# A change to a kernel

A Trainium2 kernel in Tile. Each change is traced through the code before it is run; then its result is given, and at the end why.

## The inputs

From the reference program:

~~~python
D_MODEL = 2048
BATCH = 1
SEQ = 128
DEPTH = 2
DEC_BATCH = 1
DEC_SEQ = 256
PAST_LEN = 128
GRID_W = 64
BLOCK = 128
EPS = 1e-6
A_WIDTH = 2048
A_GROUPS = 16
A_GROUP_DIM = A_WIDTH // A_GROUPS
B_WIDTH = 2048
B_HEAD_DIM = 64
B_HEADS = B_WIDTH // B_HEAD_DIM
B_GROUPS = 8
B_STATE = 128
B_CONV = 5
B_CONV_CH = B_WIDTH + 2 * B_GROUPS * B_STATE
L0_IN = 2 * A_WIDTH + A_WIDTH + B_WIDTH + B_CONV_CH + 2 * B_HEADS
L0_MIX = A_WIDTH + B_WIDTH
C_HEADS = 16
C_KV_HEADS = 4
C_HEAD_DIM = 128
C_WIDTH = C_HEADS * C_HEAD_DIM
C_KV_WIDTH = C_KV_HEADS * C_HEAD_DIM
L1_IN = C_WIDTH + 2 * C_KV_WIDTH + C_WIDTH
ROPE_THETA = 10000.0
kernel_name = "hybrid_dit_gmlp_ssd_gqa_step"
~~~

The reference program's inputs, by name, type and shape:

~~~text
x_prompt: float32 [1, 128, 2048]
x_sample: float32 [1, 256, 2048]
state_l0_ssm_fwd: float32 [1, 32, 64, 128]
state_l0_ssm_bwd: float32 [1, 32, 64, 128]
cache_l1_k: float32 [1, 128, 4, 128]
cache_l1_v: float32 [1, 128, 4, 128]
c: float32 [1, 2048]
c_ctx: float32 [2048]
mod_w0: float32 [2048, 6144]
mod_b0: float32 [6144]
norm_pre0: float32 [2048]
norm_post0: float32 [2048]
l0_w_in: float32 [2048, 12352]
l0_v_gain: float32 [2048]
l0_w_s: float32 [16, 128, 128]
l0_b_s: float32 [16, 128]
l0_conv_w: float32 [5, 4096]
l0_conv_b: float32 [4096]
l0_dt_bias: float32 [2, 32]
l0_a_log: float32 [2, 32]
l0_d_skip: float32 [2, 32]
l0_ssm_norm: float32 [2048]
l0_w_out: float32 [4096, 2048]
mod_w1: float32 [2048, 6144]
mod_b1: float32 [6144]
norm_pre1: float32 [2048]
norm_post1: float32 [2048]
l1_w_in: float32 [2048, 5120]
l1_q_norm: float32 [128]
l1_k_norm: float32 [128]
l1_w_out: float32 [2048, 2048]
~~~

## The kernel

This version passes the check below. Parts that the changes do not touch are left out, as marked.

~~~python
from contextlib import ExitStack
import numpy as np
import concourse.bass as bass
import concourse.tile as tile
from concourse import mybir
F32 = mybir.dt.float32
F32R = mybir.dt.float32r
AF = mybir.ActivationFunctionType
ALU = mybir.AluOpType
AX = mybir.AxisListType
PS = bass.MemoryType.PSUM
D = 2048
P = 128
NT = 3
T = NT * P
KC = D // P
EPS = 1e-6
PADW = 2 + P + 2 + 2 * P + 2
UNIT = 1024
TCKW = dict()
MM = 5
NR = 4
NS = 3
SLACK = -1.6
ET = mybir.EngineType
EVENTS = {1: (5,), 2: (5,), 3: (5,), 4: (3, 5, 7), 5: (0, 3, 6), 6: (0, 3, 6), 7: (0, 3, 6)}
KEEP = (ET.PE, ET.Activation, ET.DVE, ET.Pool, ET.SP)
class Clock:
    def __init__(self):
        self.at = dict.fromkeys(("PE", "V", "S", "G", "SP", "DMA"), 0.0)
        self.ready, self.used = {}, {}
    @staticmethod
    def keys(ap):
        lo = ap.offset
        hi = lo + sum((n - 1) * st for st, n in list(ap.ap)[1:])
        return [(ap.name, b) for b in range(lo // 128, hi // 128 + 1)]
    def when(self, *aps, e=None):
        t = 0.0
        for ap in aps:
            for k in self.keys(ap):
                end, by = self.ready.get(k, (0.0, e))
                t = max(t, end if by == e else end + 0.12)
        return t
    def last(self, ap, e=None):
        return max([self.when(ap, e=e)] + [self.used.get(k, 0.0) for k in self.keys(ap)])
    def note(self, e, op, a, kw):
        args = list(a) + list(kw.values())
        out = kw["out"] if "out" in kw else a[0]
        outs = [out] + ([kw["accum_out"]] if "accum_out" in kw else [])
        ins = [x for x in args if hasattr(x, "offset") and not any(x is o for o in outs)]
        n = 1
        for st, m in list(out.ap)[1:]:
# ... lines 53 to 62 left out
        else:
            if e == "PE":
                c = n / 2400 if a[1].dtype == F32R else 0.11 if op == "transpose" else max(n, 64) / 600
                if out.shape[0] == 32:
                    c *= 0.27
            elif e == "V":
                c = 0.07 + n / (150 if op == "reciprocal" else 960) + 0.06 * psum
            elif e == "S":
                c = 0.1 + n / 1250
            else:
# ... lines 73 to 81 left out
    def __init__(self, engine, name, clock):
        self.engine, self.name, self.clock = engine, name, clock
    def __getattr__(self, op):
        f = getattr(self.engine, op)
        def call(*a, **kw):
            i = f(*a, **kw)
            self.clock.note(self.name, op, a, kw)
            return i
        return call
class Pairs:
    def __init__(self, pool):
        self.pool, self.tiles = pool, {}
    def add(self, j):
        if j // 2 not in self.tiles:
            self.tiles[j // 2] = self.pool.tile([P, 2, T], F32R, name=f"r{j // 2}")
    def __getitem__(self, at):
        return self.tiles[at[1] // 2][(at[0], at[1] % 2) + tuple(at[2:])]
def build(tc, A, O):
    nc = tc.nc
    clock = Clock()
    V, S, G, PE, SP = (Timed(e, n, clock) for e, n in (
        (nc.vector, "V"), (nc.scalar, "S"), (nc.gpsimd, "G"), (nc.tensor, "PE"), (nc.sync, "SP")))
    BF16 = mybir.dt.bfloat16
    with ExitStack() as ctx:
        def pool(name, bufs=1, space=None, st=ctx, **kw):
            if space is not None:
                kw["space"] = space
            return st.enter_context(tc.tile_pool(name=name, bufs=bufs, **kw))
        const = pool("const")
        raws = pool("raws", NR)
        spl = pool("spl", NS)
        acts = pool("acts")
        small = pool("small", 4)
        mm = pool("mm", MM, PS)
# ... lines 116 to 118 left out
        live = [0]
        sm_free = [0.0] * (8 - MM)
        def spawn(g):
            gens.append([g, 0.0])
        def tick():
            now = clock.at["PE"] + SLACK
            moved = False
            for e in list(gens):
                if e[1] > now:
                    continue
                try:
                    c = next(e[0])
                    e[1] = 0.0 if c is None else clock.when(*c) if isinstance(c, tuple) else clock.when(c)
                    moved = moved or c is not None
                except StopIteration:
# ... lines 134 to 136 left out
        def until(cond):
            n = 0
            while not cond():
                if not tick():
                    clock.at["PE"] += 0.2
                n += 1
                assert n < 2000
        def drain():
            until(lambda: not gens)
        def has(*f):
            return all(x in flags for x in f)
        def bank():
            until(lambda: live[0] < MM)
            live[0] += 1
            return mm.tile([P, 512], F32, name="mm")
        def free():
            live[0] -= 1
        def smt():
            until(lambda: sm_free)
            sm_free.remove(min(sm_free))
            return sm.tile([P, 512], F32, name="sm")
        def take():
            while not sm_free or min(sm_free) > clock.at["PE"] + SLACK:
                yield
            return smt()
        def give(ps):
            sm_free.append(clock.last(ps))
        plan = []
        def planned(kind, arr, idx):
            for i in idx:
                plan.append((kind, arr, i))
        state = {"dma": 0, "pre": 0, "next": 0, "ring": 0, "raws": 0}
        held = {}
        def split(r, h, l):
            S.activation(h, r, AF.Copy)
            V.tensor_sub(l, r, h.bitcast(F32))
        def loads(i):
            while state["dma"] < len(plan):
# ... lines 175 to 181 left out
                else:
# ... lines 183 to 185 left out
                    r = raws.tile([P, UNIT], F32, name="raw")
# ... lines 187 to 191 left out
        def slots(kind):
            if kind != "w":
                ks = kept[kind]
                n = len(ks) - (2 if kind == "k" else 0)
                if 0 <= n < 6:
                    if n % 3 == 0:
                        name = ("hH", "hL", "aH", "aL")[n // 3 + (2 if kind == "k" else 0)]
                        kept[kind, "buf"] = (ah["pool"] if name == "aH" else acts).tile(
# ... lines 200 to 203 left out
            h = spl.tile([P, UNIT], F32R, name="wh")
            l = spl.tile([P, UNIT], F32R, name="wl")
# ... lines 206 to 227 left out
        def unit(want="w"):
            while plan[state["next"]][0] == "m":
                advance(state["next"])
                state["next"] += 1
            i = state["next"]
            assert (plan[i][0] == "raw") == (want == "raw")
            advance(i)
            state["next"] += 1
            return held.pop(i)
        def wstat(ps, xh, xl, k0=0):
            for uu in range(k0 // 8, 2):
                _, h, l = unit()
                hv = h.rearrange("p (k c) -> p k c", k=8)
                lv = l.rearrange("p (k c) -> p k c", k=8)
                for kk in range(8):
                    k = uu * 8 + kk
                    PE.matmul(ps, hv[:, kk], xh[:, k], start=k == k0, stop=False)
                    PE.matmul(ps, hv[:, kk], xl[:, k], start=False, stop=False)
                    PE.matmul(ps, lv[:, kk], xh[:, k], start=False, stop=k == KC - 1)
                    tick()
        def xstat(pss, xh, xl, tiles=(0, 1, 2), k0=0, k1=KC, again=None):
# ... lines 249 to 267 left out
        def mixed(arr, idx, extra, every):
            for n, i in enumerate(idx):
                plan.append(("w", arr, i))
                for _ in range(int((n + 1) * every) - int(n * every)):
                    if extra:
                        plan.append(("m",) + extra.pop(0))
        planned("raw", "win0", [0])
        half = [(g, i) for g in (1, 2, 3) for i in range(4)][:sum(len(e) - 1 for e in EVENTS.values()) + 2]
        base = {1: 17, 2: 25, 3: 41}
        rest = list(half)
        def plan_half():
            g, i = rest.pop(0)
            planned("w", "win0", [base[g] + 2 * i])
# ... lines 281 to 292 left out
        def plan_group(g, b):
            for i in range(4):
                planned("w", "win0", range(b + 2 * i + ((g, i) in half), b + 2 * i + 2))
# ... lines 296 to 305 left out
        planned("a", "wout0", range(56, 64))
        hold["a"] = len(plan) + NS - 2
        planned("k", "win1", range(8))
        hold["k"] = len(plan) + NS - 2
        planned("w", "win1", range(8, 10))
        mixed("win1", range(10, 80), gate1, 0.46)
# ... lines 312 to 318 left out
        cT = const.tile([P, KC, 2], F32, name="cT")
        SP.dma_start(out=cT, in_=A["cond"])
        scol = const.tile([P, KC, 2], F32, name="scol")
        sel = const.tile([P, 2], F32, name="sel")
        vec = const.tile([P, 12, KC], F32, name="vec")
        cm = const.tile([P, 4, P], F32, name="cm")
        ident, m_le, m_ge, m_one = (cm[:, i] for i in range(4))
        npre = (vec[:, 0], vec[:, 1])
        vgain, normg = vec[:, 2], vec[:, 3]
        npost = (vec[:, 4], vec[:, 5])
        modb = (vec[:, 6:9], vec[:, 9:12])
        mgr = const.tile([P, P], F32R, name="mgr")
        mlr = const.tile([P, P], F32R, name="mlr")
        convw = const.tile([P, 32, 6], F32, name="convw")
        nhalf = const.tile([P, 4], F32, name="nhalf")
        G.memset(nhalf, -0.5)
        modA = [const.tile([P, KC, 2], F32, name=f"modA{l}") for l in range(2)]
        modB = [const.tile([P, KC, 2], F32, name=f"modB{l}") for l in range(2)]
        gcol = const.tile([P, 2, KC], F32, name="gcol")
        acc = const.tile([P, 2, 512], F32, name="acc")
        gate_d = [tc.dram_tile([32, P], F32, name=f"gate{l}") for l in range(2)]
        x1_d = tc.dram_tile([NT, P, D], F32, name="x1d")
        hH = acts.tile([P, KC, T], F32R, name="hH")
        hL = acts.tile([P, KC, T], F32R, name="hL")
        stx = ExitStack()
        px = pool("px", 1, st=stx, side="right")
        x0 = px.tile([P, NT, D], F32, name="x0")
        early = acts.tile([P, 6, UNIT], F32, name="aL")
# ... lines 347 to 351 left out
        def bc(ap, shape):
            return ap.to_broadcast(shape)
        def rstd(src, n, k=1, eps=EPS):
            t = small.tile([P, 4], F32, name="rs_t")
            r = small.tile([P, 4], F32, name="rs_r")
            V.tensor_scalar(t[:, :k], src, 1.0 / n, eps, op0=ALU.mult, op1=ALU.add)
            G.tensor_tensor(r[:, :k], t[:, :k], nhalf[:, :k], op=ALU.pow)
            return r
        def total(s):
            sr = small.tile([P, 1], F32, name="sr")
            V.tensor_reduce(sr, s, AX.X, ALU.add)
            return rstd(sr, D)
        def cols(n):
            return slice(n * 512, (n + 1) * 512)
        S.activation(scol, cT, AF.Tanh, scale=0.5)
        V.scalar_tensor_tensor(scol, scol, 1.0, cT, op0=ALU.add, op1=ALU.mult)
        V.tensor_scalar_mul(scol, scol, 0.5)
        def fold_mod(layer, j, n, sh, scl):
            b = modb[layer]
            V.tensor_tensor(modB[layer][:, j:j + n], sh, bc(b[:, 0, j:j + n].unsqueeze(2), [P, n, 2]), op=ALU.add)
            m = modA[layer][:, j:j + n]
            V.tensor_tensor(m, scl, bc(b[:, 1, j:j + n].unsqueeze(2), [P, n, 2]), op=ALU.add)
            V.scalar_tensor_tensor(m, m, 1.0, bc(npre[layer][:, j:j + n].unsqueeze(2), [P, n, 2]),
                                   op0=ALU.add, op1=ALU.mult)
        def mod_done(layer, blk):
            yield acc
            ps = yield from take()
            for c in range(2):
                for i in range(2):
                    j = 32 * (2 * c + i)
                    PE.matmul(ps[j:j + 32, 0:256], m_one[:, 0:32], acc[:, c, i * 256:(i + 1) * 256],
                              start=True, stop=True)
            flags.discard("acc")
            mr = small.tile([P, 256], F32, name="mr", bufs=1)
            S.activation(mr, ps[:, 0:256], AF.Copy)
            give(ps)
            yield mr
            ps = yield from take()
            for i in range(2):
                PE.transpose(ps[:, i * P:(i + 1) * P], mr[:, i * P:(i + 1) * P], ident)
            pv = ps[:, 0:256].rearrange("p (i c h x) -> p h i c x", i=2, c=2, h=2)[:, :, :, :, 0]
            if blk < 8:
                fold_mod(layer, 2 * blk, 2, pv[:, 0], pv[:, 1])
            else:
                for h in range(2):
                    js = slice(4 * blk - 32 + 2 * h, 4 * blk - 30 + 2 * h)
                    gv = gcol[:, :, js].rearrange("p c q -> p q c")
                    V.tensor_tensor(gv, pv[:, h], bc(modb[layer][:, 2, js].unsqueeze(2), [P, 2, 2]), op=ALU.add)
                    V.tensor_tensor(gv, gv, bc(npost[layer][:, js].unsqueeze(2), [P, 2, 2]), op=ALU.mult)
            give(ps)
            if blk == 11:
                yield gcol
                ps = yield from take()
                PE.transpose(ps[0:32, 0:P], gcol.rearrange("p c j -> p (c j)"), ident)
                g = small.tile([32, P], F32, name="mr", bufs=1)
                S.activation(g, ps[0:32, 0:P], AF.Copy)
                give(ps)
                S.dma_start(out=gate_d[layer], in_=g)
            flags.add(("mod", layer, blk))
# ... lines 411 to 423 left out
                        V.scalar_tensor_tensor(acc[:, c], rv[:, kk], s, acc[:, c], op0=ALU.mult, op1=ALU.add)
            if idx % 8 == 7:
                flags.add("acc")
                spawn(mod_done(layer, blk))
        std = ExitStack()
        pd = pool("pd", 1, st=std)
        st = ExitStack()
        p0 = pool("p0", 1, st=st)
        xT = p0.tile([P, KC, T], F32, name="xT")
        sc = p0.tile([P, KC, 32], F32, name="sc")
        strict = p0.tile([P, 2, P], F32, name="strict")
        S.dma_start(out=strict, in_=A["masks"][:, 4:6])
        V.memset(sc, 0.0)
        V.tensor_copy(sc[:, :, 0:2], scol)
        dtr = unit("raw")[0]
        dth = p0.tile([P, KC, 64], F32R, name="dth")
        dtl = p0.tile([P, KC, 64], F32R, name="dtl")
        split(dtr, dth.rearrange("p k c -> p (k c)"), dtl.rearrange("p k c -> p (k c)"))
        def x_in(t):
            x = x0[:, t]
            ss = small.tile([P, 4], F32, name="ss")
            jk = p0.tile([P, 512], BF16, name="junk")
            for q in range(4):
                S.activation(jk, x[:, cols(q)], AF.Square, accum_out=ss[:, q:q + 1])
            r = total(ss)
            V.tensor_scalar_mul(x, x, r[:, 0:1])
        def x_transpose(t):
            x = x0[:, t]
            for q in range(4):
                ps = smt()
                for i in range(4):
                    PE.transpose(ps[:, i * P:(i + 1) * P], x[:, (4 * q + i) * P:(4 * q + i + 1) * P], ident)
                S.activation(xT[:, 4 * q:4 * q + 4, t * P:(t + 1) * P],
                             ps.rearrange("p (a b) -> p a b", a=4), AF.Copy)
                give(ps)
# ... lines 459 to 461 left out
        def mod_cols(b, rb):
# ... lines 463 to 468 left out
            hb = p0.tile([P, 2, T], F32, name="hb", bufs=1)
            for i in range(2):
                j = 2 * b + i
                for c, cs in ((0, slice(0, P)), (1, slice(P, T))):
                    V.tensor_scalar(hb[:, i, cs], xT[:, j, cs], modA[0][:, j, c:c + 1], modB[0][:, j, c:c + 1],
                                    op0=ALU.mult, op1=ALU.add)
            js = slice(2 * b, 2 * b + 2)
            split(hb, hH[:, js], hL[:, js])
        def one(o, wh, wl, k, stop):
            PE.matmul(o, wh, hH[:, k], start=k == 0, stop=False)
            PE.matmul(o, wh, hL[:, k], start=False, stop=False)
            PE.matmul(o, wl, hH[:, k], start=False, stop=stop)
        def partial(b):
            _, h, l = unit()
            hv = h.rearrange("p (k i c) -> p k i c", k=2, i=4)
            lv = l.rearrange("p (k i c) -> p k i c", k=2, i=4)
            for kk in range(2):
                k = 2 * b + kk
                pend.append((one, (dt_ps[0:64, :T], dth[:, k], dtl[:, k], k, k == KC - 1)))
                for i in range(4):
                    pend.append((one, (first[i][:, :T], hv[:, kk, i], lv[:, kk, i], k, k == KC - 1)))
        part = {}
        def half_k():
            g, i = half[len(part)]
            part[g, i] = row((12, 8, 6)[g - 1] + i)
            _, h, l = unit()
            hv = h.rearrange("p (k c) -> p k c", k=8)
            lv = l.rearrange("p (k c) -> p k c", k=8)
            ps = smt()
            for k in range(8):
                pend.append((one, (ps[:, :T], hv[:, k], lv[:, k], k, k == 7)))
            pend.append((S.activation, (part[g, i], ps[:, :T], AF.Copy)))
            pend.append((give, (ps,)))
        def some(n):
            for _ in range(min(n, len(pend))):
                f, a = pend.pop(0)
                f(*a)
        rows = []
        def row(j):
            return rows[j // 2][:, j % 2]
        rb = None
        for b in range(8):
# ... lines 511 to 531 left out
            if b == 0:
                stx.close()
                pr = pool("pr", 1, st=stx, side="right")
                rows += [pr.tile([P, 2, T], F32, name=f"r{j}") for j in range(KC // 2)]
            rb = p0.tile([P, 512], F32, name="rb", bufs=1)
            S.activation(rb, ps, AF.Copy)
            give(ps)
            if b == 0:
                S.dma_start(out=convw, in_=A["convw"])
                V.tensor_copy(mgr, strict[:, 0])
                V.tensor_copy(mlr, strict[:, 1])
        some(len(pend))
        half_k()
# ... lines 545 to 551 left out
        for i in range(4):
            part[0, i] = row(2 + i)
            S.activation(part[0, i], first[i][:, :T], AF.Copy)
            free()
        st.close()
        stv = ExitStack()
        pv0 = pool("pv0", 1, st=stv, side="right")
        aH = Pairs(pr)
        aL = acts.tile([P, KC, T], F32R, name="aL")
        yb = pv0.tile([P, NT, 512], F32, name="v0")
        st = ExitStack()
        pw = pool("pw", 1, st=st)
        dtt = pd.tile([P, NT, 64], F32, name="dtt")
        da = pd.tile([P, NT, 64], F32, name="da")
        dah = pd.tile([P, NT, 64], F32R, name="dah")
        dal = pd.tile([P, NT, 64], F32R, name="dal")
        wdt = pd.tile([P, NT, 64], F32, name="wdt")
        ec = pd.tile([P, NT, 64], F32, name="ec")
        tot = pd.tile([P, NT, 64], F32, name="tot")
        dsk2 = pd.tile([P, 2, 32], F32, name="dsk2")
        dsk = pd.tile([P, 32], F32, name="dsk")
        arow = pd.tile([P, 64], F32, name="arow")
        dtb = pd.tile([64, 1], F32, name="dtb")
# ... lines 575 to 577 left out
        xpad = [pw.tile([P, PADW], F32, name=f"xpad{i}") for i in range(2)]
        for xp in xpad:
            G.memset(xp, 0.0)
        CW = PADW - 4
        def dt_gen():
            V.tensor_tensor(dsk, dsk2[:, 0], dsk2[:, 1], op=ALU.add)
            S.activation(arow, arow, AF.Exp)
            z, e, u = (pw.tile([64, T], F32, name="E", bufs=3) for _ in range(3))
            lg = pw.tile([64, T], F32, name="M", bufs=1)
            eq = pw.tile([64, T], F32, name="tmp", bufs=1)
# ... lines 588 to 616 left out
            yield da
            for n, (lo, hi) in enumerate(((mgr.bitcast(F32), mlr.bitcast(F32)), (m_le, m_ge), (m_one, m_one))):
                ps = yield from take()
                pv = ps[:, :NT * 64].rearrange("p (a b) -> p a b", a=NT)
# ... lines 621 to 625 left out
            V.tensor_scalar_mul(ec, ec, 0.5)
            V.tensor_scalar_mul(dtt, dtt, 0.25)
            flags.add("dt")
        cst = {}
        cvl = [0]
        xpl = [None, None]
        def conv_gen(g, i, ps):
            ch = (2 * g, 2 * g + 1, 16 + g, 24 + g)[i]
            xp = xpad[i % 2]
            while cvl[0] >= 2:
                yield
            cvl[0] += 1
            while xpl[i % 2] is not None:
                yield
            xpl[i % 2] = i
            for o, cs in ((2, slice(0, P)), (4 + P, slice(P, T))):
                dst = xp[:, o:o + cs.stop - cs.start]
                if g == 0:
                    G.tensor_copy(dst, part[g, i][:, cs])
                elif (g, i) in half:
                    V.tensor_tensor(dst, ps[:, cs], part[g, i][:, cs], op=ALU.add)
                else:
                    S.activation(dst, ps[:, cs], AF.Copy)
            if g > 0:
                free()
            c = pw.tile([P, CW], F32, name="cv", bufs=2)
            V.tensor_scalar(c, xp[:, 0:CW], convw[:, ch, 0:1], convw[:, ch, 5:6], op0=ALU.mult, op1=ALU.add)
            for j in range(1, 5):
                if j % 2:
                    yield c
                V.scalar_tensor_tensor(c, xp[:, j:j + CW], convw[:, ch, j:j + 1], c, op0=ALU.mult, op1=ALU.add)
            xpl[i % 2] = None
            yield c
            in_row = g % 2 == 1 and (g < 7 or i < 2)
            before = (6, i) if g == 7 and i > 1 else (5, i + 2) if g == 7 else (g - 2, i)
            while before[0] >= 0 and ("cs", *before) not in flags:
                yield
            o = row((14 if g == 7 else 12) + i) if in_row else pw.tile([P, T], F32, name=f"cs{i}", bufs=1)
            for d, cs in ((0, slice(0, P)), (2, slice(P, T))):
                S.activation(o[:, cs], c[:, cs.start + d:cs.stop + d], AF.Tanh, scale=0.5)
            for d, cs in ((0, slice(0, P)), (2, slice(P, T))):
                V.scalar_tensor_tensor(o[:, cs], o[:, cs], 1.0, c[:, cs.start + d:cs.stop + d],
                                       op0=ALU.add, op1=ALU.mult)
            cvl[0] -= 1
            cst[g, i] = o
            flags.add(("conv", g, i))
        zpt = {}
        def zs_gen(q, pss):
            yield
            while q > 0 and ("zfree", 2 * q - 1) not in flags:
                yield
            zp = pw.tile([P, NT, 512], F32, name="zs", bufs=1)
            for t in range(NT):
                S.activation(zp[:, t], pss[t], AF.Tanh, scale=0.5)
                V.scalar_tensor_tensor(zp[:, t], zp[:, t], 1.0, pss[t], op0=ALU.add, op1=ALU.mult)
                free()
                yield
            zpt[q] = zp
            flags.add(("zs", q))
        Et = {}
        def decay_gen():
            while "da" not in flags:
                yield
            for g in range(8):
                hs, hb = slice(4 * g, 4 * g + 4), slice(32 + 4 * g, 36 + 4 * g)
                for t in range(NT):
# ... lines 692 to 695 left out
                    for n, (src, hsl, msk, lhs) in enumerate(((dah, hs, m_le, mgr), (dal, hs, m_le, mgr),
                                                              (dah, hb, m_ge, mlr), (dal, hb, m_ge, mlr))):
                        R = pw.tile([P, 4, P], F32R, name="R", bufs=2)
                        G.tensor_tensor(R, bc(msk.unsqueeze(1), [P, 4, P]),
                                        bc(src[:, t, hsl].bitcast(F32).unsqueeze(2), [P, 4, P]), op=ALU.mult)
                        todo.append((lhs, R, n))
                        if n % 2 == 1:
                            yield R
# ... lines 704 to 708 left out
                    E = pw.tile([P, 4, P], F32, name="E", bufs=3)
# ... lines 710 to 713 left out
        def ssd_gen():
            for g in range(8):
                hs, hb = slice(4 * g, 4 * g + 4), slice(32 + 4 * g, 36 + 4 * g)
                h0 = pw.tile([P, 2, 256], F32, name="h0", bufs=1)
                SP.dma_start(out=h0, in_=A["h0"][g])
                while not has(*[("conv", g, i) for i in range(4)]):
                    yield
                cs = [cst[g, i] for i in range(4)]
                hm = pw.tile([P, 2, 256], F32, name="hm", bufs=1)
                xb = pw.tile([P, NT, T], F32, name="xb", bufs=1)
                yield (cs[0], cs[1], cs[2])
                for t in range(NT):
                    ps = yield from take()
                    for i in range(3):
                        PE.transpose(ps[:, i * P:(i + 1) * P], cs[i][:, t * P:(t + 1) * P], ident)
                    S.activation(xb[:, t], ps[:, :T], AF.Copy, scale=0.5)
                    give(ps)
                flags.update((("cs", g, 0), ("cs", g, 1)))
                while "dt" not in flags:
                    yield
                def xh(t):
                    return xb[:, t, 0:256].rearrange("p (h c) -> p h c", h=4)
                def xwt(t, d):
                    xw = pw.tile([P, 4, 64], F32, name=f"xw{d}", bufs=1)
                    G.tensor_tensor(xw, xh(t), bc(wdt[:, t, (hs, hb)[d]].unsqueeze(2), [P, 4, 64]), op=ALU.mult)
                    return xw.rearrange("p h c -> p (h c)")
                while g > 1 and ("gated", g - 2) not in flags:
                    yield
                U, M, ys, yTs = {}, {}, {}, {}
                def cb(t):
                    seg = slice(t * P, (t + 1) * P)
                    yield cs[3]
                    pc = yield from take()
                    PE.matmul(pc[:, :P], cs[2][:, seg], cs[3][:, seg], start=True, stop=True)
                    U[t] = pw.tile([P, 2, P], F32, name="U", bufs=1)
                    V.tensor_tensor(U[t][:, 0], pc[:, :P], m_le, op=ALU.mult)
                    V.tensor_tensor(U[t][:, 1], pc[:, :P], m_ge, op=ALU.mult)
                    give(pc)
                def mk_m(t):
                    m = M[t] = pw.tile([P, 4, P], F32, name="M", bufs=1)
                    for h in range(4):
                        V.tensor_scalar_mul(m[:, h], U[t][:, 0], dtt[:, t, 4 * g + h:4 * g + h + 1])
                        V.scalar_tensor_tensor(m[:, h], U[t][:, 1], dtt[:, t, 32 + 4 * g + h:33 + 4 * g + h], m[:, h],
                                               op0=ALU.mult, op1=ALU.add)
                    V.tensor_tensor(m, m, Et[g, t], op=ALU.mult)
                    flags.add(("E", g, t))
                def y_t(t):
                    yield M[t]
                    py = yield from take()
                    for h in range(4):
                        j = 64 * (h % 2)
                        PE.matmul(py[j:j + 64, (h // 2) * P:(h // 2 + 1) * P], xb[:, t, h * 64:(h + 1) * 64],
                                  M[t][:, h], start=True, stop=True)
                    yTs[t] = pw.tile([P, 256], F32, name="yT", bufs=1)
                    S.activation(yTs[t], py[:, :256], AF.Copy)
                    give(py)
                def y_back(t):
                    yield yTs[t]
                    py = yield from take()
                    for i in range(2):
                        PE.transpose(py[:, i * P:(i + 1) * P], yTs[t][:, i * P:(i + 1) * P], ident)
                    V.tensor_tensor(ys[t], ys[t], py[:, :256], op=ALU.add)
                    give(py)
                def off(t):
                    Cf = cs[3][:, t * P:(t + 1) * P]
                    yield hm
                    po = yield from take()
                    PE.matmul(po[:, 0:256], Cf, h0[:, 0] if t == 1 else hm[:, 0], start=True, stop=True)
                    PE.matmul(po[:, 256:512], Cf, hm[:, 1] if t == 1 else h0[:, 1], start=True, stop=True)
                    tmp = pw.tile([P, 2, 256], F32, name="tmp", bufs=1)
# ... lines 784 to 787 left out
                    give(po)
                    G.tensor_tensor(ys[t], ys[t], tmp[:, 0], op=ALU.add)
                    G.tensor_tensor(ys[t], ys[t], tmp[:, 1], op=ALU.add)
                xw = [xwt(0, 0), xwt(0, 1)]
                yield from cb(0)
# ... lines 793 to 798 left out
                so = pw.tile([P, 4, P], F32, name="tmp", bufs=1)
# ... lines 800 to 814 left out
                ps = yield from take()
                for d, t in ((0, 1), (1, 2)):
                    PE.matmul(ps[:, d * 256:(d + 1) * 256], xb[:, t, 256:T], xw[d], start=True, stop=True)
                hmf = hm.rearrange("p a b -> p (a b)")
                V.tensor_tensor(hmf, hmf, ps, op=ALU.add)
                give(ps)
                for t in range(NT):
                    ys[t] = yb[:, t, 0:256] if g % 2 == 0 else pw.tile([P, 256], F32, name="y", bufs=3)
                    G.tensor_tensor(ys[t].rearrange("p (h c) -> p h c", h=4), xh(t),
                                    bc(dsk[:, hs].unsqueeze(2), [P, 4, 64]), op=ALU.mult)
                yield from y_t(0)
                while ("Eok", g, 1) not in flags:
                    yield
                mk_m(1)
                yield from y_back(0)
                yield from cb(2)
                flags.add(("cs", g, 2))
                yield from off(1)
                yield from y_t(1)
# ... lines 834 to 836 left out
                yield from off(2)
                flags.add(("cs", g, 3))
                yield from y_back(1)
                yield from y_t(2)
                yield from y_back(2)
                spawn(gate_gen(g, ys))
        def gate_gen(g, ys):
            while ("zs", g // 2) not in flags:
# ... lines 845 to 847 left out
            for t in range(NT):
                y = ys[t]
                yield y
                V.tensor_tensor(y, y, zs[:, t], op=ALU.mult)
                ss = small.tile([P, 4], F32, name="ss")
                jk = pw.tile([P, 256], BF16, name="tmp", bufs=1)
                S.activation(jk, y, AF.Square, accum_out=ss[:, 0:1])
                sums.append(ss)
            flags.add(("zfree", g))
            for t in range(NT):
                yield sums[t]
                r = rstd(sums[t][:, 0:1], 256, 1, 4 * EPS)
                yield r
                V.tensor_scalar_mul(ys[t], ys[t], r[:, 0:1])
            yield (ys[0], ys[1], ys[2])
            for i in range(2):
                j = 2 * g + i
                ps = yield from take()
                for t in range(NT):
                    PE.transpose(ps[:, t * P:(t + 1) * P], ys[t][:, i * P:(i + 1) * P], ident)
                aH.add(j)
                S.activation(aH[:, j], ps[:, :T], AF.Identity, scale=normg[:, j:j + 1])
# ... lines 870 to 880 left out
        def xbc(g):
            for i in range(4):
                ps = bank()
                wstat(ps[:, :T], hH, hL, 8 if (g, i) in half else 0)
                spawn(conv_gen(g, i, ps))
# ... lines 886 to 891 left out
            xstat(pss, hH, hL, k1=8)
            xbc(2 * q)
            xstat(pss, hH, hL, k0=8)
            spawn(zs_gen(q, pss))
            xbc(2 * q + 1)
        v = []
        bst = const.tile([P, NT, 4, 6], F32, name="bst")
        def v_gen(n, pss):
            yield
            if n == 0:
                while ("ssd", 6) not in flags:
                    yield
                v.append(pv0.tile([P, NT, 512], F32, name="v0"))
            for t in range(NT):
                S.activation(v[n][:, t], pss[t], AF.Gelu_apprx_tanh)
                free()
                V.bn_stats(bst[:, t, n], v[n][:, t])
            if n == 3:
                for t in range(NT):
                    yield
                    ba = small.tile([P, 2], F32, name="ba")
                    V.bn_aggr(ba, bst[:, t])
                    r = rstd(ba[:, 1:2], 1)
                    for m in range(4):
                        V.tensor_scalar(v[m][:, t], v[m][:, t], ba[:, 0:1], r[:, 0:1],
                                        op0=ALU.subtract, op1=ALU.mult)
        for n in range(4):
            pss = [bank() for _ in range(NT)]
            xstat(pss, hH, hL)
            if n == 1:
                drain()
                st.close()
                std.close()
                st0 = ExitStack()
                po_ = pool("po", 1, st=st0)
                st1 = ExitStack()
                pv_ = pool("pv", 1, st=st1)
                out0 = [po_.tile([P, D], F32, name=f"out0_{t}") for t in range(NT)]
                v += [pv_.tile([P, NT, 512], F32, name=f"v{m}") for m in range(1, 4)]
            spawn(v_gen(n, pss))
        def b_gen(n, pss):
            yield
            for t in range(NT):
                S.activation(out0[t][:, cols(n)], pss[t], AF.Copy)
                free()
# ... lines 937 to 941 left out
        gL = acts.tile([P, KC, T], F32R, name="aL")
        def mix_load(j):
            ws = pv_.tile([P, P], F32, name="ws", bufs=2)
            SP.dma_start(out=ws, in_=A["ws"][j])
            bsr = pv_.tile([P, P], F32, name="bsr", bufs=2)
            SP.dma_start(out=bsr, in_=A["bs"][j:j + 1, :].partition_broadcast(P))
            return ws, bsr
        def mix_gen(j, ws, bsr, pu, pz):
            yield
            ug = pv_.tile([P, T], F32, name="ug")
            S.activation(ug, pu[:, :T], AF.Gelu_apprx_tanh)
            free()
            th = pv_.tile([P, T], F32, name="th")
# ... lines 955 to 961 left out
            sT = pv_.tile([P, NT, P], F32, name="sT")
# ... lines 963 to 981 left out
        def load_gate(pl, layer, n):
            gn = pl.tile([P, 2, 512], F32, name="gn", bufs=2)
            src = gate_d[layer].rearrange("(c n a) b -> n c (a b)", c=2, n=4)[n]
            SP.dma_start(out=gn, in_=src.partition_broadcast(P))
            return gn
# ... lines 987 to 990 left out
        stv.close()
        pb = pool("pb", 1, st=st0)
        gns = [load_gate(pb, 0, 0)]
        sq = [pb.tile([P, 4], F32, name=f"sq{t}") for t in range(NT)]
        xstat(pss, gH, gL, k0=14)
        def a_out(n, t, ps, fast):
            o = out0[t][:, cols(n)]
            V.tensor_tensor(o, o, ps, op=ALU.add)
            free()
            jk = pb.tile([P, 512], BF16, name="jk", bufs=2)
            S.activation(jk, o, AF.Square, accum_out=sq[t][:, n:n + 1])
            (V if fast else G).tensor_tensor(o, o, gns[n][:, 0 if t == 0 else 1], op=ALU.mult)
        def a_gen(n, pss):
            yield
            gns.append(load_gate(pb, 0, n + 1))
            for t in range(NT):
                a_out(n, t, pss[t], False)
                yield
# ... lines 1009 to 1014 left out
        s2s = [pb.tile([P, 4], F32, name=f"s2{t}") for t in range(NT)]
        def x_load(t):
            xrs[t] = pb.tile([P, D], F32, name="xr", bufs=2)
            SP.dma_start(out=xrs[t], in_=A["x"][t])
        def x1_gen(t):
            r = total(sq[t])
            yield
            for n in range(4):
                o = out0[t][:, cols(n)]
                V.scalar_tensor_tensor(o, o, r[:, 0:1], xrs[t][:, cols(n)], op0=ALU.mult, op1=ALU.add)
                jk = pb.tile([P, 512], BF16, name="jk", bufs=2)
                S.activation(jk, o, AF.Square, accum_out=s2s[t][:, n:n + 1])
                if n % 2:
                    yield
# ... lines 1029 to 1032 left out
        def to_x(t, q):
            xn = xnT[t, q] = pb.tile([P, 512], F32, name="xn", bufs=2)
            S.activation(xn, out0[t][:, cols(q)], AF.Copy, scale=rr[t][:, 0:1])
        def to_t(t, q):
            xn = xnT[t, q]
            ps = xnT[t, q] = bank() if q % 2 else smt()
            for i in range(4):
                PE.transpose(ps[:, i * P:(i + 1) * P], xn[:, i * P:(i + 1) * P], ident)
        def to_b(t, q, E):
            c = 0 if t == 0 else 1
            ps = xnT[t, q]
            hb = xnT[t, q] = pb.tile([P, 4, P], F32, name="hb", bufs=2)
            for i in range(4):
                j = 4 * q + i
                m, b = modA[1][:, j, c:c + 1], modB[1][:, j, c:c + 1]
                if E is S:
                    S.activation(hb[:, i], ps[:, i * P:(i + 1) * P], AF.Identity, scale=m, bias=b)
                else:
# ... lines 1051 to 1055 left out
        def to_h(t, q):
            ts = slice(t * P, (t + 1) * P)
            hb = xnT[t, q]
            js = slice(4 * q, 4 * q + 4)
            S.activation(hH[:, js, ts], hb, AF.Copy)
            G.tensor_sub(hL[:, js, ts], hb, hH[:, js, ts].bitcast(F32))
# ... lines 1062 to 1079 left out
        hH = acts.tile([P, KC, T], F32R, name="hH")
        hL = acts.tile([P, KC, T], F32R, name="hL")
# ... lines 1082 to 1122 left out
        to_h(2, 0)
        xstat(pss, hH, hL, (0, 1), 14)
        to_t(2, 1)
        rk = {}
        def k_norm(pl, t, ps):
            ss = small.tile([P, 4], F32, name="ss")
            jk = pl.tile([P, P], BF16, name="jk", bufs=2)
            for h in range(4):
                S.activation(jk, ps[:, h * P:(h + 1) * P], AF.Square, accum_out=ss[:, h:h + 1])
            rk[t] = rstd(ss, P, 4)
        ps2 = bank()
        for q in range(4):
            if q > 1:
                k_norm(pb, q - 2, pss[q - 2])
            if q < 3:
                to_b(2, q + 1, V)
# ... lines 1139 to 1148 left out
        oH = ah["pool"].tile([P, KC, T], F32R, name="aH")
        oL = acts.tile([P, KC, T], F32R, name="aL")
        st = ExitStack()
        pk = pool("pk", 1, st=st)
        pa = pool("pa", 1, st=st)
        kT = pk.tile([P, 4, 4 * P], F32, name="kT")
        vv = pk.tile([P, 4, 512], F32, name="vv")
        SP.dma_start(out=kT[:, :, P:2 * P], in_=A["ckT"])
        SP.dma_start(out=vv[:, 1], in_=A["cv"])
        qkn = pk.tile([P, 2, P], F32, name="qkn")
        SP.dma_start(out=qkn, in_=A["qkn"].partition_broadcast(P))
        kq = pa.tile([P, 4, T], F32, name="zs", bufs=2)
        def k_out(t, ps):
            V.tensor_tensor(kq[:, :, t * P:(t + 1) * P], ps.rearrange("p (h c) -> p h c", h=4),
                            bc(rk[t].unsqueeze(2), [P, 4, P]), op=ALU.mult)
            free()
        for t in (0, 1):
            k_out(t, pss[t])
        tab = pk.tile([P, 2, 2, 2, P], F32, name="tab")
        def make_tab():
            rot = pa.tile([P, 2, 2, P], F32, name="of", bufs=1)
            SP.dma_start(out=rot, in_=A["rot"])
            for w in (1, 0):
                G.tensor_tensor(tab[:, w, 0], rot[:, 0], bc(qkn[:, w].unsqueeze(1), [P, 2, P]), op=ALU.mult)
                q4 = qkn[:, w].rearrange("p (a b c) -> p a b c", a=2, b=2)
                for b in range(2):
                    G.tensor_tensor(tab[:, w, 1].rearrange("p t (a b c) -> p t a b c", a=2, b=2)[:, :, :, b],
                                    rot[:, 1].rearrange("p t (a b c) -> p t a b c", a=2, b=2)[:, :, :, b],
                                    bc(q4[:, :, 1 - b].unsqueeze(1), [P, 2, 2, 32]), op=ALU.mult)
                yield
        def rope(q, t, which, dst, flag):
# ... lines 1180 to 1183 left out
            else:
                ro = pa.tile([P, 4, 2, 2, 32], F32, name="ro", bufs=1)
# ... lines 1186 to 1201 left out
        def k_seq(ps):
            yield
            k_norm(pa, 2, ps)
            yield rk[2]
            k_out(2, ps)
            yield from make_tab()
            yield tab
            for t in range(NT):
                c = 0 if t == 0 else (t + 1) * P
                yield from rope(kq[:, :, t * P:(t + 1) * P], t, 1, lambda: kT[:, :, c:c + P], ("k", t))
            flags.add("k done")
        spawn(k_seq(ps2))
        def v1_gen(pss):
            yield
            for t in range(NT):
                S.activation(vv[:, 0 if t == 0 else t + 1], pss[t], AF.Copy)
                free()
            SP.dma_start(out=O[5], in_=vv[:, 0])
            flags.add("vv")
# ... lines 1221 to 1224 left out
        scale = 1.0 / float(P) ** 0.5
        def q_gen(g, pss):
            yield
            rq, qs = [], []
            for t in range(NT):
                ss = small.tile([P, 4], F32, name="ss")
                jk = pa.tile([P, P], BF16, name="jk", bufs=2)
                for h in range(4):
                    S.activation(jk, pss[t][:, h * P:(h + 1) * P], AF.Square, accum_out=ss[:, h:h + 1])
                rq.append(rstd(ss, P, 4))
            for t in range(NT):
                while g > 0 and ("q", g - 1, t) not in flags:
                    yield
                yield rq[t]
                q = pa.tile([P, 4, P], F32, name="qn", bufs=3)
                V.tensor_tensor(q, pss[t].rearrange("p (h c) -> p h c", h=4), bc(rq[t].unsqueeze(2), [P, 4, P]),
                                op=ALU.mult)
                free()
                qs.append(q)
            for t in range(NT):
                while g > 0 and ("sc", g - 1, t) not in flags:
                    yield
                def dst():
                    qT[g, t] = pa.tile([P, 4, P], F32, name="qT", bufs=3)
                    return qT[g, t]
                yield from rope(qs[t], t, 0, dst, ("q", g, t))
        def z_gen(g, h, ps):
            yield
            if h == 0:
                while g == 1 and "k done" not in flags:
                    yield
                zst[g] = pa.tile([P, 4, T], F32, name="zs", bufs=2)
            S.activation(zst[g][:, h], ps[:, :T], AF.Tanh, scale=0.5)
            V.scalar_tensor_tensor(zst[g][:, h], zst[g][:, h], 1.0, ps[:, :T], op0=ALU.add, op1=ALU.mult)
            free()
            flags.add(("z", g, h))
        heads, po, done = [0], {}, {}
        def head_gen(g, t, h):
# ... lines 1263 to 1265 left out
            PE.matmul(ps[:, :w], qT[g, t][:, h], kT[:, g, k0 * P:k0 * P + w], start=True, stop=True)
            if h == 3:
                flags.add(("sc", g, t))
            mx = small.tile([P, 4], F32, name="mx", bufs=6)
            V.reduce_max(mx[:, 0:1], ps[:, :w], AX.X)
            V.tensor_scalar_mul(mx[:, 0:1], mx[:, 0:1], -scale)
            p = pa.tile([P, T], F32, name="p", bufs=4)
            S.activation(p[:, :w], ps[:, :w], AF.Exp, scale=scale, bias=mx[:, 0:1], accum_out=mx[:, 1:2])
            give(ps)
            yield p
            V.reciprocal(mx[:, 2:3], mx[:, 1:2])
            V.tensor_scalar_mul(p[:, :w], p[:, :w], mx[:, 2:3])
            yield p
# ... lines 1279 to 1281 left out
            pT = pa.tile([P, 3, P], F32, name="pT", bufs=3)
# ... lines 1283 to 1295 left out
            if done[g, t] == 4:
# ... lines 1297 to 1299 left out
                of = pa.tile([P, 4, P], F32, name="of", bufs=1)
# ... lines 1301 to 1337 left out
        out1 = [pf.tile([P, D], F32, name=f"out1_{t}") for t in range(NT)]
        sq = [pf.tile([P, 4], F32, name=f"sq{t}") for t in range(NT)]
        def o_out(n, t, ps):
            jk = pf.tile([P, 512], BF16, name="jk", bufs=2)
            S.activation(jk, ps, AF.Square, accum_out=sq[t][:, n:n + 1])
            V.tensor_tensor(out1[t][:, cols(n)], ps, gns[n][:, 0 if t == 0 else 1], op=ALU.mult)
            free()
        def o_gen(n, pss, tiles):
            yield
            if n < 3 and len(gns) == n + 1:
                gns.append(load_gate(pf, 1, n + 1))
            for t in tiles:
                o_out(n, t, pss[t])
        xr = [pf.tile([P, D], F32, name=f"xr{t}") for t in range(NT)]
        for t in range(NT):
            SP.dma_start(out=xr[t], in_=x1_d[t])
        def finish(t, n, E=V):
            o = xr[t][:, cols(n)]
            E.scalar_tensor_tensor(o, out1[t][:, cols(n)], rr[t][:, 0:1], o, op0=ALU.mult, op1=ALU.add)
            dst = O[0] if t == 0 else O[1][(t - 1) * P:t * P, :]
            SP.dma_start(out=dst[:, cols(n)], in_=o)
        def finish_gen(t):
            rr[t] = total(sq[t])
            yield
            for n in range(4):
                finish(t, n)
                yield
# ... lines 1365 to 1391 left out
def in_order(tc):
    last = {}
    for i in tc.nc.cur_bb.bb.instructions:
        e = i.engine
        if e not in KEEP:
            continue
        if e in last:
            tc.add_manual_dep(i, last[e], mybir.DependencyInfo(mybir.DependencyClass.NoSync,
                                                               mybir.DependencyReason.DATA), reason="in_order")
        last[e] = i.name
def _wstat(w, first, n):
    k = w.shape[0] // P
    a = w[:, first:first + n * P].reshape(2, k // 2, P, n, P)
    return np.ascontiguousarray(a.transpose(3, 0, 2, 1, 4)).reshape(n * 2, P, UNIT)
def _xstat(w, first, n, width):
    per = UNIT // width
    k = w.shape[0] // P
    a = w[:, first:first + n * width].reshape(k // per, per, P, n, width)
    return np.ascontiguousarray(a.transpose(3, 0, 2, 1, 4)).reshape(n * (k // per), P, UNIT)
def _cols(v):
    return np.ascontiguousarray(v.reshape(KC, P).T)
# ... lines 1413 to 1418 left out
        cs = [slice(8192 + 256 * g, 8448 + 256 * g), slice(10240 + 128 * g, 10368 + 128 * g),
              slice(11264 + 128 * g, 11392 + 128 * g)]
# ... lines 1421 to 1473 left out
_OUTS = [(P, D), (2 * P, D), (D, P), (D, P), (P, 512), (P, 512)]
def kernel(**inputs):
# ... lines 1476 to 1479 left out
    for name, a in _layout(inputs).items():
        arrays[f"in_{name}_dram"] = a
        ins[name] = nc.dram_tensor(f"in_{name}_dram", a.shape, mybir.dt.from_np(a.dtype), kind="ExternalInput").ap()
    for i, shape in enumerate(_OUTS):
        outs.append(nc.dram_tensor(f"out_{i}_dram", shape, F32, kind="ExternalOutput").ap())
# ... lines 1485 to 1491 left out
~~~

## The check

Each version is built for the chip and then run in the instruction-level simulator with its race detector on. The run must end, and the outputs must be finite and agree with the reference within bounds. A version can fail by a data race, a semaphore race, a deadlock, NaN or inf, wrong values, a read of memory that it has not written, or a refusal by the build. The simulator fills memory that was never written with NaN and refuses most reads of bytes that still belong to an earlier tile. Tile gives a tile its slot at its first write; tiles of one tag take their slots in the order in which the code first writes them, while other ready work may be reordered; a deadlock over slots is found when the kernel is built. The race detector takes semaphore waits and drains, with what follows from them, as order. Queue order serves between TensorE's matmuls and transposes, except in the row-tile case below; on another engine it does not order a compute instruction's write after an earlier compute instruction's read, whatever the distance. It also counts as data races, when nothing orders them, two engines on one PSUM bank and 32-partition quadrant, reads included; two matmuls from different row tiles of one tiling mode into one bank and quadrant; and two Pool instructions in which different Q7 cores both read or both write the same 16 partitions, the cores being counted from each operand's start partition. A wait on an engine's compute instruction covers its earlier compute instructions. Most reads of SBUF or PSUM bytes last written under another tensor's name are refused, padding included.

## Change 1, to the kernel above

~~~diff
--- before.py
+++ after.py
@@ -19,8 +19,8 @@
 UNIT = 1024
 TCKW = dict()
 MM = 5
-NR = 4
-NS = 3
+NR = 3
+NS = 4
 SLACK = -1.6
 ET = mybir.EngineType
 EVENTS = {1: (5,), 2: (5,), 3: (5,), 4: (3, 5, 7), 5: (0, 3, 6), 6: (0, 3, 6), 7: (0, 3, 6)}
@@ -327,9 +327,6 @@
         vgain, normg = vec[:, 2], vec[:, 3]
         npost = (vec[:, 4], vec[:, 5])
         modb = (vec[:, 6:9], vec[:, 9:12])
-        mgr = const.tile([P, P], F32R, name="mgr")
-        mlr = const.tile([P, P], F32R, name="mlr")
-        convw = const.tile([P, 32, 6], F32, name="convw")
         nhalf = const.tile([P, 4], F32, name="nhalf")
         G.memset(nhalf, -0.5)
         modA = [const.tile([P, KC, 2], F32, name=f"modA{l}") for l in range(2)]
@@ -427,6 +424,9 @@
                 spawn(mod_done(layer, blk))
         std = ExitStack()
         pd = pool("pd", 1, st=std)
+        mgr = pd.tile([P, P], F32R, name="mgr")
+        mlr = pd.tile([P, P], F32R, name="mlr")
+        convw = pd.tile([P, 32, 6], F32, name="convw")
         st = ExitStack()
         p0 = pool("p0", 1, st=st)
         xT = p0.tile([P, KC, T], F32, name="xT")
@@ -819,7 +819,7 @@
                 V.tensor_tensor(hmf, hmf, ps, op=ALU.add)
                 give(ps)
                 for t in range(NT):
-                    ys[t] = yb[:, t, 0:256] if g % 2 == 0 else pw.tile([P, 256], F32, name="y", bufs=3)
+                    ys[t] = yb[:, t, (g % 2) * 256:(g % 2 + 1) * 256]
                     G.tensor_tensor(ys[t].rearrange("p (h c) -> p h c", h=4), xh(t),
                                     bc(dsk[:, hs].unsqueeze(2), [P, 4, 64]), op=ALU.mult)
                 yield from y_t(0)
@@ -895,7 +895,7 @@
             spawn(zs_gen(q, pss))
             xbc(2 * q + 1)
         v = []
-        bst = const.tile([P, NT, 4, 6], F32, name="bst")
+        vst = []
         def v_gen(n, pss):
             yield
             if n == 0:
@@ -905,12 +905,15 @@
             for t in range(NT):
                 S.activation(v[n][:, t], pss[t], AF.Gelu_apprx_tanh)
                 free()
-                V.bn_stats(bst[:, t, n], v[n][:, t])
+                if n > 0:
+                    V.bn_stats(vst[0][:, t, n], v[n][:, t])
+                if n == 1:
+                    V.bn_stats(vst[0][:, t, 0], v[0][:, t])
             if n == 3:
                 for t in range(NT):
                     yield
                     ba = small.tile([P, 2], F32, name="ba")
-                    V.bn_aggr(ba, bst[:, t])
+                    V.bn_aggr(ba, vst[0][:, t])
                     r = rstd(ba[:, 1:2], 1)
                     for m in range(4):
                         V.tensor_scalar(v[m][:, t], v[m][:, t], ba[:, 0:1], r[:, 0:1],
@@ -927,6 +930,7 @@
                 st1 = ExitStack()
                 pv_ = pool("pv", 1, st=st1)
                 out0 = [po_.tile([P, D], F32, name=f"out0_{t}") for t in range(NT)]
+                vst.append(pv_.tile([P, NT, 4, 6], F32, name="vst"))
                 v += [pv_.tile([P, NT, 512], F32, name=f"v{m}") for m in range(1, 4)]
             spawn(v_gen(n, pss))
         def b_gen(n, pss):
@@ -1126,7 +1130,7 @@
         rk = {}
         def k_norm(pl, t, ps):
             ss = small.tile([P, 4], F32, name="ss")
-            jk = pl.tile([P, P], BF16, name="jk", bufs=2)
+            jk = pl.tile([P, P], BF16, name="jk", bufs=2 if pl is pb else 1)
             for h in range(4):
                 S.activation(jk, ps[:, h * P:(h + 1) * P], AF.Square, accum_out=ss[:, h:h + 1])
             rk[t] = rstd(ss, P, 4)
@@ -1228,7 +1232,7 @@
             rq, qs = [], []
             for t in range(NT):
                 ss = small.tile([P, 4], F32, name="ss")
-                jk = pa.tile([P, P], BF16, name="jk", bufs=2)
+                jk = pa.tile([P, P], BF16, name="jk", bufs=1)
                 for h in range(4):
                     S.activation(jk, pss[t][:, h * P:(h + 1) * P], AF.Square, accum_out=ss[:, h:h + 1])
                 rq.append(rstd(ss, P, 4))
@@ -1269,7 +1273,7 @@
             mx = small.tile([P, 4], F32, name="mx", bufs=6)
             V.reduce_max(mx[:, 0:1], ps[:, :w], AX.X)
             V.tensor_scalar_mul(mx[:, 0:1], mx[:, 0:1], -scale)
-            p = pa.tile([P, T], F32, name="p", bufs=4)
+            p = pa.tile([P, T], F32, name="p", bufs=3)
             S.activation(p[:, :w], ps[:, :w], AF.Exp, scale=scale, bias=mx[:, 0:1], accum_out=mx[:, 1:2])
             give(ps)
             yield p
~~~

### Trace

**Step 1. The hunks.**
- `NR` 4→3 and `NS` 3→4: slots of tag `raw` (4 KiB each), slots of `wh` and `wl` (4 KiB each), and the `hold` indices through `NS - 2`.
- `mgr`, `mlr`, `convw` move from `const` to `pd`, which `std` closes.
- `ys[t]`: odd groups move from tag `y` (3 slots of 1 KiB) to `yb[:, t, 256:512]`.
- `bst` in `const` becomes `vst[0]` in `pv_`. `bn_stats` of `v[0]` is postponed to the n=1 generator.
- `jk` in `pa` goes from 2 slots to 1.
- `p` in `pa` goes from 4 slots to 3.

**Step 2. Ring depths.** Does a raw ring of 3 with a split ring of 4 break anything? `unit()` calls `advance(i)` and pops `held`. `advance` and `loads` are only partly printed, so their lookahead is not traced. In the printed part, `wstat` and `xstat` consume each unit as it comes. The `hold` indices use `NS - 2`, now 2, so they follow the ring. Nothing printed fails here.

**Step 3. Space in the `pw` phase, in bytes.** The Trainium skill's page on SBUF leaves about 208 KiB of 224 usable.
- `const`: 128+128+32+768+2048+32+256+256+128+4096 = 7872.
- `raws` 12288, `spl` 8 × 4096 = 32768, `acts` 3 × 24576 = 73728. Running total 126656.
- `small`: the four-slot [P,≤4] tags at 32 bytes a slot, `mx` and `mr`, about 1856. Total 128512.
- `pr` 24576, `pv0` 6144. Total 159232.
- `pd`: 512+512+768, seven of 768, 256+128+256+32 = 7840. Total 167072.
- `pw`: xpad 3136, E 6144, M 2048, tmp 2048, cv 3136, cs 6144, zs 6144, R 4096, h0 2048, hm 2048, xb 4608, xw 2048, U 1024, yT 1024 = 45696.

The sum is 212768, which is just under. The version before was about 0.7 KiB lower. It fits as far as printed tiles go; tiles in left-out lines are not known.

**Step 4. Lifetime of `mgr`, `mlr`, `convw`.** Who writes them, and is the pool open? `pd` opens before `p0`. At b=0, `S.dma_start(out=convw, ...)` and two `V.tensor_copy` calls write them. Their printed readers are `conv_gen`, `decay_gen` and `dt_gen`. `std.close()` comes after `drain()`, and `drain` runs until `gens` is empty. All of those readers are in the code by then. Closed by `drain()` before `st.close()`.

**Step 5. `vst`.** `v_gen(0, ...)` now skips `bn_stats`. `vst.append(...)` runs before `spawn(v_gen(1, ...))`, so `vst[0]` exists at the first use. `v_gen(1)` reads `v[0]`, which is complete because `drain()` precedes its spawn. Indices n=0..3 are all written before `bn_aggr` in `v_gen(3)`: n=1 writes columns 0 and 1, n=2 writes 2, n=3 writes 3. The shape [P,NT,4,6] is unchanged and operands stay in SBUF on VectorE. This also holds.

**Step 6. `yb` columns between neighbouring groups.** With g=0 on 0:256 and g=1 on 256:512, do they overlap? No: the tile is [P, NT, 512]. For g=2 the guard `while g > 1 and ("gated", g - 2) not in flags` covers the reuse of columns, and g=3 after g=1 goes the same way. Accesses to one tile are ordered by Tile in any case. Values are fine up to g=7.

**Step 7. Who else takes the `yb` slot?** `yb = pv0.tile([P, NT, 512], F32, name="v0")` is tag `v0` in a pool with bufs=1. `v_gen(0)` does `v.append(pv0.tile([P, NT, 512], F32, name="v0"))` after `while ("ssd", 6) not in flags: yield`. That wait names group 6, formerly the last user of `yb`, since group 7 wrote tag `y`. Now group 7 uses `yb[:, t, 256:512]`, and the diff leaves the wait at 6.

The accessors of `yb` for g=7 include the `G.tensor_tensor(ys[t]...)` initial writes, `V.tensor_tensor(ys[t], ys[t], py...)`, the additions in `off`, and in `gate_gen(7)` the Square on `S` and the transposes on `PE`. If `v_gen(0)` writes `v[0]` before these in the code, the new tile waits for `yb` to be released, and release waits for all accessors.

**Step 8. Does `v_gen(0)` come before group 7 ends?** By the model clock, the last `wstat` for (7,3) ends just before `xstat` of n=0. That `xstat` has 16 × 3 × 3 = 144 matmuls of 512/2400 = 0.213 us, about 31 us, plus the side PE work. `v_gen(0)` is spawned right after it.

Group 7 cannot start before `("conv", 7, 3)`. `conv_gen` has three data yields, and each resumes only when PE is 1.6 us past readiness, so it takes roughly 8 us. The chain then holds, among other things, three `xb` rounds, `cb(0)`, the state product, `y_t(0)`, `y_back(0)`, `cb(2)`, `off(1)`, `y_t(1)`, `off(2)`, `y_back(1)`, `y_t(2)`, `y_back(2)`, then `gate_gen(7)` with its y, sums, r and transpose yields. About 20 hops of 2 us or more make some 40 us. That exceeds the roughly 23 us remaining.

Group 6's gate was spawned as group 7 began and needs only a few hops, so `("ssd", 6)` should be set by then, though the line that sets it is left out. Waiting longer is no way out: n=1 needs three more banks with 3 of 5 live, so `bank()` ticks until `v_gen(0)` calls `free()`, and `v_gen(0)` runs as soon as flag 6 is there. `drain()` comes only after the n=1 `xstat`.

**Step 9. What follows.** `S.activation(v[0][:, 0], pss[0], ...)` is then placed on ScalarE before group 7's `S.activation(jk, y, AF.Square, ...)`, whose `y` is `yb`. `in_order` pins each engine to code order. The v0 write needs the slot of `yb`, whose release needs that Square, which stands behind the v0 write on the same engine. This is a cycle over slots, found at build time.

**Step 10. Remaining places.** `jk` with one slot in `pa` is a junk output written on ScalarE alone and never read. `p` with three slots: `heads` and the limit on live heads are left out. Each `p` is last read by its transposes into `pT`, which also has three slots. Nothing printed shows a cycle there.

**Step 11. Weighing.** The space is tight but adds up, and the moved tiles and statistics are sound. The fault is the unchanged wait on `("ssd", 6)` while group 7 now lives in `yb`. It depends on group 7 being unfinished when `v_gen(0)` runs, which the model clock makes very likely. The forecast is a deadlock over the `v0` slot when the kernel is built.

Verdict before the run: it deadlocks (chance of passing: 14 in 100).

### Result

The version deadlocked.

~~~text
DeadlockException: Deadlock detected!
Tile v0_5869 (needed by I-5870, InstActivation from kernel.py::87) is waiting for a slot of tag 'v0' (without tag= or offset=, a tile's tag is its name) of pool 'pv0' (bufs=1); all of that tag's slots are held by v0_1239.
Tile mm_5873 (needed by I-5886, InstMatmult from kernel.py::87) is waiting for a slot of tag 'mm' (without tag= or offset=, a tile's tag is its name) of pool 'mm' (bufs=5); all of that tag's slots are held by mm_5485, mm_5486, mm_5487, mm_5863, mm_5864.
Tile raw_5909 (needed by I-5910, InstDMACopy from kernel.py::87) is waiting for a slot of tag 'raw' (without tag= or offset=, a tile's tag is its name) of pool 'raws' (bufs=3); all of that tag's slots are held by raw_5801, raw_5807, raw_5878.
If the tiles on a line above must be live at the same time, raise bufs= for their tag or give some of them another tag.
  line 1489, in kernel: with tile.TileContext(nc, **TCKW) as tc:
~~~

## Trying a fix

Steps 7 to 9 found this fault: v0_5869 is v_gen(0)'s tile, and v0_1239 is yb, which group 7 still uses when ("ssd", 6) opens the wait. The repair tried here holds v_gen(0) until the last printed transposes of both groups 6 and 7.

~~~diff
--- before.py
+++ after.py
@@ -866,4 +866,6 @@
                 for t in range(NT):
                     PE.transpose(ps[:, t * P:(t + 1) * P], ys[t][:, i * P:(i + 1) * P], ident)
+                if i == 1:
+                    flags.add(("yb", g))
                 aH.add(j)
                 S.activation(aH[:, j], ps[:, :T], AF.Identity, scale=normg[:, j:j + 1])
@@ -900,5 +902,5 @@
             yield
             if n == 0:
-                while ("ssd", 6) not in flags:
+                while not has(("yb", 6), ("yb", 7)):
                     yield
                 v.append(pv0.tile([P, NT, 512], F32, name="v0"))
~~~

The flag follows the last printed transposes that read yb, so the v0 write comes later in code order than all printed accesses to yb. While bank() waits for the third bank of n=1, its ticks advance group 7, which takes sm tiles, so no circular wait on mm is seen. Remaining risks are the narrow space total in `pa` by the printed tiles, and `p` with three slots, whose limit on live heads is not printed. Chance of passing: 72 in 100.

The patched version passed the check.

The run confirms that the build now orders its instructions and that the check passes; the patched version was not run on a chip. The patch cures the fault and keeps group 7 in `yb`. `v_gen(0)` now waits for group 7, so the n=0 Gelu and the freeing of its three banks come later in code. The hunks for `p` and `jk` were not run alone.

## Why change 1 failed

The deciding rule is Tile's slot rule: a new tile of a tag with one slot waits until every access to the old tile is done. `in_order` adds code order on each engine, so an old access that stands later on ScalarE can never go first. Before the change, group 7 wrote tag `y`, so group 6 was the last user of `yb` and the wait on `("ssd", 6)` was enough. The message names the two tiles of tag `v0` but not the access to `yb` that was still open; that it was the Square on ScalarE is step 9's reading of the code.

On a chip. The build stops while the instructions are being ordered, so no program exists and nothing reaches a chip.

The trace in hindsight. The forecast was right. Step 7 decided it, by asking who else takes `yb`'s slot and finding the wait left at group 6; step 9 followed it to ScalarE's code order.

The sum of step 3 recounts: 212768 bytes, just under the limit and 736 bytes above the version before. In step 8, 144 matmuls at 0.213 us give about 31 us.

Step 8's "About 20 hops" and its 40 us were an estimate, and the line that sets `("ssd", 6)` is left out. The deadlock, and the pass once `v_gen(0)` waited for group 7 too, bear out that `v_gen(0)` had written before `yb`'s last access in code. Steps 2 and 10 rested partly on left-out lines of `advance`, `loads` and `head_gen`, and step 3's total excluded unseen tiles. The patched version kept the ring depths, the slots of `p` and `jk` and the moved tiles, and passed, so none of them fails the check in that version.

To carry over. When a change moves a later loop trip into a shared single-slot tile, check that the flag guarding the next tile of that tag names the new last user. With engines pinned to code order, the next tile of a single-slot tag, written before the old tile's last access in code on an engine where such an access, or work it needs, stands behind the write, deadlocks the build.
